# A change to a kernel

A Trainium2 kernel in Tile. Each change is traced through the code before it is run; then its result is given, and at the end why.

## The inputs

From the reference program:

~~~python
D_MODEL = 1024
BATCH = 1
SEQ = 512
DEPTH = 1
GRID_W = 64
CTX_LEN = 256
EPS = 1e-6
N_MOD = 6
HG_HEADS = 8
HG_DK = 128
HG_DV = 128
HG_WIDTH = HG_HEADS * HG_DK
HG_CHUNK = 32
CONV_WIDTH = D_MODEL
CONV_K = 3
N_HEADS = 16
N_KV_HEADS = 4
HEAD_DIM = 64
GQA_GROUP = N_HEADS // N_KV_HEADS
ATTN_WIDTH = N_HEADS * HEAD_DIM
KV_WIDTH = N_KV_HEADS * HEAD_DIM
Q_BLOCK = 128
ROPE_THETA = 10000.0
ATTN_SCALE = HEAD_DIM ** -0.5
N_BRANCHES = 3
IN_SPLITS = (HG_WIDTH,) * 5 + (CONV_WIDTH,) * 3 + (ATTN_WIDTH, KV_WIDTH, KV_WIDTH) + (D_MODEL,) * N_BRANCHES
IN_WIDTH = 5 * HG_WIDTH + 3 * CONV_WIDTH + ATTN_WIDTH + 2 * KV_WIDTH + N_BRANCHES * D_MODEL
N_EXPERTS = 16
EXPERT_FF = 1024
CAPACITY_FACTOR = 2
DEPTH_2 = 2
N_MIXERS = 2
N_LAYERS_A = (DEPTH_2 + 1) // 2
N_LAYERS_B = DEPTH_2 // 2
MLA_HEADS = 8
QK_NOPE = 128
QK_ROPE = 64
V_DIM = 128
Q_LORA = 384
KV_LORA = 256
SWA_HEADS = 16
SWA_KV_HEADS = 4
SWA_HEAD_DIM = 64
WINDOW = 128
D_FF = 4 * D_MODEL
BLOCK_Q = 128
def setup_inputs(seed=0):
    out = dict(first_inputs(seed))
    for name, value in second_inputs(seed + 1).items():
        if name != "x":
            out[name + "_2"] = value
    return out
def setup_inputs(seed=0):
    import zlib
    import numpy as np
    out = dict(_drawn_inputs(seed))
    spreads = {}
    factors = {'ctx': 6.885,
     'c_ctx': 2.835,
     'norm2_g': 2.966,
     'hg_norm_g': 4.711,
     'q_norm_g': 8.0,
     'k_norm_g': 8.0,
     'g_mix_2': 6.463,
     'mla_g_q_2': 8.0,
     'mla_g_kv_2': 8.0,
     'swa_b_qkv_2': 8.0,
     'swa_sinks_2': 145.909,
     'swa_b_o_2': 31.294}
    for name, (base, spread) in spreads.items():
        noise = np.random.default_rng([zlib.crc32(name.encode()), seed]).standard_normal(out[name].shape)
        drawn = base * np.exp(spread * noise) if base else spread * noise
        out[name] = jnp.asarray(drawn.astype(out[name].dtype))
    for name, factor in factors.items():
        out[name] = (out[name] * factor).astype(out[name].dtype)
    return out
~~~

## The kernel

This version passes the check below. Parts that the changes do not touch are left out, as marked.

~~~python
from contextlib import ExitStack
from itertools import islice
import numpy as np
import concourse.bass as bass
import concourse.tile as tile
from concourse import mybir
from concourse._compat import with_exitstack
F32 = mybir.dt.float32
F32R = mybir.dt.float32r
I32 = mybir.dt.int32
U8 = mybir.dt.uint8
AF = mybir.ActivationFunctionType
OP = mybir.AluOpType
AX = mybir.AxisListType
PSUM = bass.MemoryType.PSUM
D = 1024
S = 512
CTX = 256
ALL, HALVES = slice(0, S), (slice(0, S // 2), slice(S // 2, S))
KT = 8
# ... lines 21 to 27 stand in the diff
    f = np.float32
    rows = S // 64
    row = np.repeat(np.arange(rows), 64).astype(f)
    col = np.tile(np.arange(64), rows).astype(f)
    inv = np.power(f(10000.0), -np.arange(0, 32, 2, dtype=f) / f(32)).astype(f)
    ang = np.concatenate([row[:, None] * inv, col[:, None] * inv], axis=-1).astype(f)
    p = np.arange(128)
    pair = (p % 64) // 2
    rope = np.stack([np.cos(ang.astype(np.float64)).astype(f)[:, pair].T,
                     np.sin(ang.astype(np.float64)).astype(f)[:, pair].T], axis=1)
    perm = np.zeros((128, 2, 128), f)
    for m in range(128):
        perm[m ^ 1, 0, m] = -1.0 if m % 2 == 0 else 1.0
        perm[m ^ 32, 1, m] = -1.0 if (m % 64) < 32 else 1.0
    sel = np.zeros((128, 128), f)
    for q in range(128):
        sel[q, q % 32] = 1.0
    dist = 128 + p[:, None] - np.arange(256)[None, :]
    dist = np.where((dist >= 0) & (dist < 128), dist, 1e32).astype(f)
    inv2 = np.power(f(10000.0), -np.arange(32, dtype=f) / f(32)).astype(f)
    s = np.arange(32)
    masks = [(((s[:, None] // m) ^ (s[None, :] // m)) == 1) for m in (16, 8, 4, 2, 1)]
    masks = np.concatenate([np.tile(x, (4, 1)) for x in masks], axis=1).astype(f)
    eye = np.tile(np.eye(32, dtype=f), (4, 1))
    big = np.concatenate([sel, eye, inv2[p % 32][:, None], (p % 64 + 1)[:, None], perm.reshape(128, -1),
                          dist, rope.reshape(128, -1)], axis=1).astype(f)
    return np.ascontiguousarray(big), np.ascontiguousarray(masks)
N_FEW = 128 + 32 + 2
N_BIG = N_FEW + 256 + 256
class Flow:
    def __init__(self, k, raw_bufs=3, part_bufs=3):
        self.k = k
        self.plan = []
        self.pos = self.loaded = self.parted = 0
        self.nraw, self.nparts, self.bufs = raw_bufs, part_bufs, part_bufs
        self.raw, self.parts = {}, {}
        self.engines = ("act", "dve")
    def add(self, key, w, pieces, rows=None):
        self.plan.append((key, w, pieces, rows))
    def load(self):
        nc, k = self.k.nc, self.k
        _, w, pieces, rows = self.plan[self.loaded]
        r0, r1 = rows or (0, w.shape[0])
        kt = (r1 - r0) // 128
        t = k.p_raw.tile([128, kt, 128], F32, tag="raw", name="raw", bufs=self.nraw)
        o = 0
        for c0, n in pieces:
            nc.sync.dma_start(t[:, :, o:o + n], w[r0:r1, c0:c0 + n].rearrange("(k p) f -> p k f", p=128))
            o += n
        assert o == 128
        self.raw[self.loaded] = t
        self.loaded += 1
    def part(self, pool=None):
        k = self.k
        pool, bufs = (pool, 1) if pool else (k.p_raw, self.bufs)
# ... lines 83 to 93 left out
        self.parts[self.parted] = (hi, lo)
        self.parted += 1
    def fill(self, parts=True):
        n, there = len(self.plan), self.loaded
        more = True
        while more:
            more = False
            if self.parted < self.loaded and (self.parted < there or self.parted <= self.pos):
                if len(self.parts) < (self.nparts if parts is True else parts):
                    self.part()
                    more = True
            if self.loaded < n and self.loaded - self.parted < self.nraw:
                self.load()
                more = True
# ... lines 108 to 114 left out
class Kernel:
    def __init__(self, ctx, tc, I, out):
        self.ctx, self.tc, self.nc, self.I, self.out = ctx, tc, tc.nc, I, out
        nc = self.nc
        ctx.enter_context(tc.manual_schedule())
        self.pc = ctx.enter_context(tc.tile_pool(name="const", bufs=1))
# ... lines 121 to 152 left out
    def turn_bank(self):
        return self.p_turn.tile([128, S], F32, tag="tr", name="tr", bufs=2)
    def pool(self, es, name, bufs=1, **kw):
        return es.enter_context(self.tc.tile_pool(name=name, bufs=bufs, reuse_waits="tile", **kw))
    def pad(self, pool, n):
        pool.tile([128, n // 4], F32, name="pad")
    def ps(self, n=S, name="mm"):
# ... lines 160 to 168 left out
    def first_constants(self, pin):
# ... lines 170 to 172 left out
        self.ident = self.pc.tile([128, 128], F32, name="ident")
        self.ts(self.ident, jp, 0.0, None, OP.is_equal)
# ... lines 175 to 209 left out
        nc, I = self.nc, self.I
# ... lines 211 to 225 left out
    def vectors(self, pin, name, items):
# ... lines 227 to 239 left out
        def turn():
            ps = self.ps(128, "vt")
            nc.tensor.transpose(ps, st, self.ident)
# ... lines 243 to 247 left out
    def condition_vectors(self, pin):
        I = self.I
        self.v = {}
        return self.vectors(pin, "vec0", [("c", I["c"][0], 1), ("c_ctx", I["c_ctx"], 1), ("c_2", I["c_2"][0], 1)])
    def first_vectors(self, pin):
        I = self.I
# ... lines 254 to 257 left out
        I, pin = self.I, self.p_first
# ... lines 259 to 272 left out
    def first_mods(self, pool, bufs):
        w = self.I["ada_w"][0]
        loads, held = [], []
        def load():
            k = len(loads)
            if k < KT:
                t = pool.tile([128, KT, 2, 128], F32, tag="modw", name="modw", bufs=bufs)
                for q in range(2):
                    c = slice(q * D + k * 128, q * D + k * 128 + 128)
                    self.nc.sync.dma_start(t[:, :, q], w[:, c].rearrange("(k p) f -> p k f", p=128))
                loads.append(t)
        def products(k):
            t, ps = loads[k], self.ps(256, "mod")
# ... lines 286 to 291 left out
        def sums(k):
            sb, ps = held.pop(0), self.ps(256, "mod")
# ... lines 294 to 297 left out
        return load, products, sums
    def mod_load(self, pool, tag, bufs, queue):
# ... lines 300 to 302 left out
        queue.dma_start(t, w[:, j * 128:j * 128 + 256].rearrange("(k p) f -> p k f", p=128))
        return i, j, t
    def modulate(self, pool, n, bufs, bank, cuts=1, late=2):
        held, ready, left, now = [], [], [n], []
        def more():
            if left[0] and len(ready) < bufs:
                left[0] -= 1
                ready.append(self.mod_load(pool, "modw", bufs, self.nc.sync))
        def finish():
            i, j, c, s = held.pop(0)
            ps = bank()
            for q in range(2):
                self.mm(ps[:, q * 128:(q + 1) * 128], s[:, q * 128:(q + 1) * 128], self.mean[D])
            self.stt(self.mods[i][:, j:j + 2, c:c + 1], ps.rearrange("p (q c) -> p q c", c=128)[:, 0:2, 0:1],
                     -2.0 * D, self.mod_bias[i][:, j:j + 2, None], OP.mult, OP.add)
        def products(i, j, t, k0, k1, sb):
            c = 2 if i else 0
            for k in range(k0, k1):
                w, x = t[:, k, :], self.cs[:, k, c:c + 1]
                if k:
                    self.stt(sb, w, x, sb, OP.mult, OP.add)
                else:
                    self.ts(sb, w, x, None, OP.mult)
            if k1 == KT:
                held.append((i, j, c, sb))
        def take():
            if now:
                a, *rest = now.pop()
                b = a + KT // cuts
                products(*rest[:3], a, b, rest[3])
                if b < KT:
                    now.append((b, *rest))
                return
            if held and (len(held) == late or not ready and not left[0]):
                finish()
            more()
            if ready:
                sb = pool.tile([128, 256], F32, tag="modsum", name="modsum", bufs=late)
                now.append((0, *ready.pop(0), sb))
                if bufs > 1:
                    take()
        for _ in range(bufs - 1):
            more()
        return take
# ... lines 347 to 350 left out
    def rstd(self, pool, ps, n=S, tag="rstd", bufs=2):
# ... lines 352 to 354 left out
    def rstd_in(self, y, t, ps, eps=None):
        col, eps = (self.eps2, EPS * EPS) if eps else (self.eps, EPS)
        self.act(y, ps, AF.Ln, scale=-2.0, bias=col)
# ... lines 358 to 362 left out
    def tokens_in(self, pool):
        nc, I = self.nc, self.I
        self.xt = []
        for t in range(6):
            x = pool.tile([128, D], F32, name=f"xt{t}")
            src = I["x"][0, t * 128:(t + 1) * 128, :] if t < 4 else I["ctx"][0, (t - 4) * 128:(t - 3) * 128, :]
            nc.sync.dma_start(x, src)
            self.xt.append(x)
    def tokens_norm(self, pool):
# ... lines 372 to 374 left out
        def squares(t):
            a, b = self.xt[t:t + 2]
# ... lines 377 to 380 left out
        def scale(t):
            a, b = self.xt[t:t + 2]
# ... lines 383 to 397 left out
    def tokens_turned(self, k, pool, P):
        nc = self.nc
        x = pool.tile([128, S + CTX], F32, tag="xn", name="xn", bufs=2)
        for t0, n, e in ((0, S, "act"), (4, CTX, "dve")):
            ps = P["tr"].tile([128, S], F32, tag="tr", name="tr")[:, 0:n]
            for t in range(n // 128):
                nc.tensor.transpose(ps[:, t * 128:(t + 1) * 128], self.xt[t0 + t][:, k * 128:(k + 1) * 128], self.ident)
            self.copy(x[:, t0 * 128:t0 * 128 + n], ps, e)
        return x
    def split(self, pool, src, n=S, tag="h", bufs=None, e=("act", "pool")):
# ... lines 408 to 410 left out
        self.copy(hi, src, e[0])
        self.tt(lo, src, hi.bitcast(F32), OP.subtract, e[1])
# ... lines 413 to 428 left out
    def start(self, ph, phc, pin, P):
        nc, f = self.nc, self.flow
        vec0 = self.condition_vectors(pin)
        bufs = 4
        load, mod_products, mod_sums = self.first_mods(pin, bufs)
        self.first_constants(pin)
        self.tokens_in(pin)
        load()
        self.first_tables()
        vec1 = self.first_vectors(pin)
        for _ in range(3):
            f.load()
            load()
# ... lines 442 to 453 left out
        slabs, done = [], [0, 0, 0]
        def products(end):
            for i, (hi, lo) in enumerate(slabs):
                for k in range(done[i], end):
# ... lines 458 to 461 left out
                done[i] = end
        for k in range(KT):
# ... lines 464 to 467 left out
            if k + 1 < KT:
                load()
# ... lines 470 to 475 left out
            elif k == 4:
                for _ in range(3):
                    f.load()
# ... lines 479 to 490 left out
    def more(self):
# ... lines 492 to 511 left out
        ps = self.ps(S, key[0])
# ... lines 513 to 536 left out
            pp = p.tile([128, 2, S], F32, tag=f"P{d}", name="P", bufs=2)
# ... lines 538 to 558 left out
        ps = self.product(("u6", j), self.h)
# ... lines 560 to 565 left out
        ps = self.product(("q", j), self.h)
# ... lines 567 to 573 left out
        ps = self.product(("u7", j), self.h)
# ... lines 575 to 587 left out
        ps = self.product(("g", j), self.h)
# ... lines 589 to 604 left out
        ps = self.product(("u5", j), self.h)
# ... lines 606 to 613 left out
    def transposed(self, src, dst, n, e="act"):
        for a in range(0, n, 4):
            b = min(n, a + 4)
            ps = self.ps(S, "tr") if a else self.turn_bank()
            for i in range(a, b):
                self.nc.tensor.transpose(ps[:, (i - a) * 128:(i - a + 1) * 128], src[:, i * 128:(i + 1) * 128],
                                         self.ident)
# ... lines 621 to 667 left out
            s = ss[d] = p.tile([128, 4, C], F32, tag=f"S{d}", name="S", bufs=1)
# ... lines 669 to 765 left out
    def mixers(self, P):
        a = self.pd.tile([8, 128, S], F32, name="a_dram")
        b = self.pd.tile([8, 128, S], F32, name="b_dram")
        with ExitStack() as es:
            P["p"] = self.pool(es, "hgrn")
            cores, st = [], None
            for j in range(10):
# ... lines 773 to 788 left out
                if j == 1:
                    self.more()
# ... lines 791 to 793 left out
    def kv_plan(self):
# ... lines 795 to 797 left out
        for j in range(EARLY):
            self.flow.add(("gate", 1, j), w, [(10752 + j * 128, 128)])
# ... lines 800 to 823 left out
    def attn_kv(self, P):
# ... lines 825 to 828 left out
        self.gates = {i: self.pd.tile([n, 128, S], F32, name=f"gates{i}") for i, n in ((1, EARLY), (2, 8))}
# ... lines 830 to 885 left out
        for j in range(EARLY):
            ps = self.product(("gate", 1, j), self.h)
            yield
            t = p.tile([128, S], F32, tag="ag", name="gate", bufs=1)
# ... lines 890 to 899 left out
    def attn_keys(self, pk):
# ... lines 901 to 906 left out
        def load(i):
            x = new("k_raw")
            for s in range(2):
                for o in range(2):
                    nc.scalar.dma_start(x[64 * o:64 * o + 64, s], self.k_dram[i, 64 * s:64 * s + 64])
            raw.append(x)
# ... lines 913 to 920 left out
        def values():
# ... lines 922 to 925 left out
        return lambda: load(0), parts, lambda: load(1), values
    def attn_order(self):
        return [("gate", 2, 0), ("gate", 2, 1), ("aq", 2), ("aq", 3), ("gate", 2, 2), ("aq", 4), ("gate", 2, 3),
                ("aq", 5), ("gate", 2, 4), ("aq", 6), ("aq", 7), *(("gate", 2, j) for j in range(5, 8))]
# ... lines 930 to 933 left out
    def attn_products(self, P, keys, then):
        for key in keys:
            hi, lo = self.flow.next(key)
            other = key in (("aq", 1), ("gate", 2, 1))
# ... lines 938 to 953 left out
        ps = P["tr"].tile([128, S], F32, tag="tr", name="q_st")
# ... lines 955 to 960 left out
        ps = P["tr"].tile([128, S], F32, tag="tr", name="q_rot")
        self.rotate(raw, ps, 0, self.rope_cos, self.rope_sin, p.tile([128, S], F32, tag="rot", name="rot", bufs=1))
# ... lines 963 to 966 left out
    def attn_heads(self, p, P, qs, extra, out):
# ... lines 968 to 988 left out
        def turn(i, b):
# ... lines 990 to 993 left out
            for c in range(4):
                s, kt = divmod(4 * b + c, 6)
                nc.tensor.transpose(ps[:, c * 128:(c + 1) * 128], probs[i, s][0][:, kt * 128:(kt + 1) * 128],
                                    self.ident)
            self.copy(flat[:, b * S:(b + 1) * S], ps, "dve" if b == 1 else "act")
        def values(i):
# ... lines 1000 to 1011 left out
        for i in range(35):
# ... lines 1013 to 1027 left out
            if i >= 3:
                values(i - 3)
        return c
    def attention(self, pout):
        nc = self.nc
        with ExitStack() as es:
            p = self.pool(es, "attn")
            P = self.banks(es, 1, sc=2, tr=2, o=1)
            nc.scalar.preload_act_table_set(EXP_LN)
            self.flow.engines = ("act", "pool")
            qs = [{} for _ in range(8)]
            live = []
            def then(key, ps):
                kind, *_, j = key
                if kind == "gate":
                    t = p.tile([128, S], F32, tag="gate", name="gate", bufs=1)
                    self.act(t, ps, AF.Copy)
                    nc.sync.dma_start(self.gates[2][j], t)
                else:
                    live.append(self.attn_q(j, ps, p, P, qs[j]))
                    next(live[-1])
            first = self.attn_products(P, [("aq", 0), ("aq", 1)], then)
            more = self.attn_products(P, self.attn_order(), then)
            def extra(i, at):
                next(more, None)
                if at == 2:
                    for g in live[-2:]:
                        next(g, None)
            def steps(g, n):
                for _ in range(n):
                    next(g, None)
            steps(first, 10)
            steps(live[0], 2)
            steps(first, 4)
            steps(more, 2)
            steps(live[1], 1)
            steps(more, 1)
            steps(live[0], 1)
            steps(more, 2)
            steps(live[1], 1)
            steps(more, 2)
            steps(live[0], 2)
            steps(more, 6)
            steps(live[1], 1)
            steps(more, 1)
            return self.attn_heads(p, P, qs, extra, pout)
    def merge_plan(self, i):
        I = self.I
        wp = I[("w_proj_a", "w_proj_b", "w_proj_c")[i]][0]
        gate = lambda j: self.flow.add(("gate", i, j), I["w_in"][0], [(9728 + i * 1024 + j * 128, 128)])
# ... lines 1078 to 1085 stand in the diff
        return [*range(EARLY, 8), *range(EARLY)] if i == 1 else range(8)
    def merge(self, i, parts, y, p, work={}, done=None, take=None):
        s = {}
        stored = [j for j in self.merge_order(i) if i and j < self.gates[i].shape[0]]
        loads = iter(stored)
        def gate(j, ps=None):
            s[j] = p.tile([128, S], F32, tag="sg", name="sg", bufs=2 if i == 2 else 3)
            self.act(s[j], ps or self.product(("gate", i, j), self.h), AF.Sigmoid)
        def load():
# ... lines 1095 to 1101 stand in the diff
        for j, ps in zip(early, first):
            gate(j, ps)
        load()
        if i == 2:
            load()
        for n, j in enumerate(self.merge_order(i)):
            if j in stored:
                self.act(s[j], s[j], AF.Sigmoid)
            elif j not in early:
                gate(j)
                if take and n % 4:
                    take()
            ps = self.product(("proj", i, j), parts)
            if i == 1:
                self.tt(y[j], s[j], ps, OP.mult)
            else:
                self.tt(s[j], s[j], ps, OP.mult)
                self.tt(y[j], y[j], s[j], OP.add)
            s.pop(j)
            if n in work:
                work[n]()
            if n or i == 2:
# ... lines 1124 to 1130 stand in the diff
            x = p.tile([128, S], F32, tag="ld", name="ld", bufs=8)
            self.nc.scalar.dma_start(x, src[k])
            out.append(x)
    def branch_parts(self, src, pool):
        hi, lo = [], []
        for k in range(8):
            a, b = self.split(pool, src[k], tag=f"br{k}", e=("act", "dve"))
            hi.append(a)
            lo.append(b)
        return hi, lo
# ... lines 1141 to 1171 stand in the diff
                first = ps
                take()
                continue
            if j > 1:
                take()
            if j == 1:
                turn(0)
                turn(1)
                done(0, first)
            if j < 7:
                turn(j + 1)
            done(j, ps)
            if j == 1:
                take()
    def norm(self, bank, weights=None):
        weights = weights or [(lambda k: self.ones32, self.mean[D])]
        part = [bank() for _ in weights]
        held, sums = {}, {}
        new = lambda name: self.pn.tile([128, S], F32, tag="nx", name=name, bufs=5)
        def add(k, c):
            for i, (w, _) in enumerate(weights):
                g = 32 * ((k + 2 * i) % 4)
                self.mm(part[i][g:g + 32, c], w(k), held[k][:, c], k < 4, k >= 4 or k == 3)
        def tile(k, c=ALL):
            if k in (2, 4, 6):
                for i in [i for i in held if i < k]:
                    add(i, ALL)
                    held.pop(i)
            if k == KT - 1:
                add(KT - 2, c)
                if c != HALVES[1]:
                    squares(c)
            else:
                square(k, c)
        def square(k, c):
            if k not in held:
                held[k] = new("nsq")
            self.act(held[k][:, c], self.x[k][:, c], AF.Square)
        def squares(c):
            sums[c.start] = [new("npart") for _ in part]
            for i, (ps, x) in enumerate(zip(part, sums[c.start])):
                self.act(x[:, c], ps[:, c], AF.Copy)
                if i == 0:
                    square(KT - 1, c)
        def total(c=ALL):
# ... lines 1217 to 1219 left out
            tot = [bank()[:, c] for _ in weights]
# ... lines 1221 to 1230 left out
    def halves(self, total, gain):
        c = HALVES[0]
        y = self.norm_rstd(next(total(c))[0])
        early = [self.scaled(k, c, gain, y) for k in range(2)]
# ... lines 1235 to 1240 left out
        return [(c, y, early), (HALVES[1], other(), [])]
# ... lines 1242 to 1245 left out
    def first_products(self, ph, gain, shift, ys, keys, banks=()):
        parts = self.h = tuple([ph.tile([128, S], F32R, name=f"h{k}{n}") for k in range(KT)] for n in "hl")
        slabs = [self.flow.next(k, False) for k in keys]
        outs = [self.ps(S, k[0]) for k in keys[len(banks):]] + list(banks)
        def split(k, c, x):
# ... lines 1251 to 1260 left out
        after = None
        for n, (c, y, early) in enumerate(ys):
            y, xs = (after if n else y), list(early)
            for k in range(KT):
                while len(xs) < min(k + 2, KT):
                    xs.append(self.scaled(len(xs), c, gain, y))
                split(k, c, xs[k])
# ... lines 1268 to 1275 left out
    def loads_ahead(self, early):
        I = self.I
        n = sum(EXPERT_BUFS)
        buffers = iter([(early, "ew", EXPERT_BUFS[0])] * EXPERT_BUFS[0])
        def more_buffers(pools, last):
            nonlocal buffers, once
            left, once = list(buffers), last
            order = [(p, "ew", m) for p, m in zip((early, *pools), EXPERT_BUFS) for _ in range(m)]
# ... lines 1284 to 1287 left out
        def send():
            nonlocal sent
            sent += 1
            for pr, m, k in islice(plan, 1):
                pool, tag, bufs = next(buffers)
                t = pool.tile([128, 2, 1024], F32, tag=tag, name="ew", bufs=bufs)
                src = I[m][0, 2 * pr:2 * pr + 2]
                if (pr, m) == (7, "w_down"):
                    t = t.rearrange("p e (k f) -> p e k f", k=4)
                    q, h = divmod(k, 2)
                    for e in range(2):
                        self.nc.sync.dma_start(t[:, e], src[e, h * S:(h + 1) * S, q * 256:(q + 1) * 256].rearrange(
                            "(k r) f -> r k f", k=4))
                else:
                    self.nc.sync.dma_start(t, src[:, k * 128:(k + 1) * 128, :].rearrange("e r f -> r e f"))
# ... lines 1303 to 1310 left out
    def router(self, pool):
        nc, I, p = self.nc, self.I, self.pxs
# ... lines 1313 to 1333 left out
        def turn(k):
            ps = self.P["tr"].tile([128, 4, 128], F32, tag="tr", name="tok_t")
            for t in range(4):
                nc.tensor.transpose(ps[:, t, :], self.x[k][:, t * 128:(t + 1) * 128], self.ident)
            for i in range(2):
                self.copy(tok[i][:, :, k * 128:(k + 1) * 128], ps[:, 2 * i:2 * i + 2], "act" if k % 2 else "dve")
        def tile(k):
            if k == 1:
                weights()
            if k and k % 2 == 0:
                add(k - 2, k - 1)
                turn(k - 2)
                turn(k - 1)
            held[k] = self.pn.tile([128, S], F32, tag="nx", name="rsq", bufs=5)
            self.act(held[k], self.x[k], AF.Square)
# ... lines 1349 to 1381 left out
    def route(self, p, ph, gain, shift, bias, tok, sums, score, send):
# ... lines 1383 to 1391 left out
        for i, e in enumerate(("act", "dve")):
            at = self.ps(S // 2, "affT")
            for t in range(2):
                nc.tensor.transpose(at[0:16, t * 128:(t + 1) * 128], aff[:, 2 * i + t, :], self.ident)
            self.copy(affT[:, i * 256:(i + 1) * 256], at[0:16], e)
        parts = []
# ... lines 1398 to 1417 left out
        for t in range(4):
            nc.tensor.transpose(sl[:, t, :], slot[:, t * 128:(t + 1) * 128], self.ident[32:48, 32:48])
# ... lines 1420 to 1442 left out
    def place_slots(self, p, pr):
        nc = self.nc
        pick = self.pn.tile([128, S], F32, tag="nx", name="pick", bufs=5)[:, 0:128]
        for r in (0, 32):
            nc.vector.tensor_copy(pick[r:r + 16].rearrange("p (a b) -> p a b", b=64),
                                  self.ident[r:r + 16, r + 2 * pr:r + 2 * pr + 2, None].to_broadcast([16, 2, 64]))
        ps = self.ps(S, "sl_rep")
# ... lines 1450 to 1452 left out
        ps = self.ps(S, "af_rep")
# ... lines 1454 to 1456 left out
        nc.vector.scalar_tensor_tensor(junk, ps, 1.0, hot.bitcast(F32), op0=OP.mult, op1=OP.mult, accum_out=w)
        return hot, w
    def experts(self, turns, ew, gain, shift, bias, tok, sums, score):
        nc = self.nc
        mods = self.mods[0]
        send, take = self.send_load, self.take_load
        with ew as es:
# ... lines 1464 to 1493 left out
            for pr in range(8):
# ... lines 1495 to 1519 left out
                for b in range(2):
                    ps = self.ps(S, "hidT")
                    for i in range(4):
                        c = (4 * b + i) * 128
                        nc.tensor.transpose(ps[:, i * 128:(i + 1) * 128], hid[:, c:c + 128], self.ident)
# ... lines 1525 to 1546 left out
            bank = [P["gu"].tile([128, 2, S], F32, tag="gu", name="gu") for _ in range(2)]
            bank = [bank[i][:, q, :] for q in range(2) for i in range(2)]
            stat, total = self.norm(lambda: bank.pop(0), weights)
# ... lines 1550 to 1552 left out
            def down(q, h):
# ... lines 1554 to 1558 left out
            def split(q):
# ... lines 1560 to 1573 left out
            for q in range(4):
                down(q, 0)
                if q:
                    add(q - 1)
                if self.flow.loaded < self.flow.nraw:
                    self.flow.load()
                down(q, 1)
                split(q)
# ... lines 1582 to 1590 left out
    def two_weights(self):
# ... lines 1592 to 1598 left out
        last = self.pt.tile([128, 128], F32, name="g2_128")
        self.pad(self.pt, 128)
        self.ts(last, self.mean[D], t[:, KT - 1:KT], None, OP.mult)
        return [(lambda k: w[:, k, :], last), (lambda k: self.ones32, self.mean[D])]
# ... lines 1603 to 1607 left out
    def mla_plan(self):
        I, f = self.I, self.flow
# ... lines 1610 to 1615 left out
        for h in range(8):
            for name in self.mla_order(h):
                src, *c = {"kn": (ukv, (h * 256, 128)), "vn": (ukv, (h * 256 + 128, 128)), "qn": (uq, (h * 192, 128)),
                           "qr": (uq, (h * 192 + 128, 64), (h * 192 + 320, 64))}[name]
                f.add((name, h), src, c)
        for j in range(8):
            f.add(("mo", j), I["mla_w_o_2"][0], [(j * 128, 128)])
    def mla_order(self, h):
        return ("kn", "vn", "qr", "qn") if h == 0 else ("kn", "qn", "vn") if h % 2 else ("qr", "kn", "qn", "vn")
    def load_positions(self):
        src = self.I["positions_2"]
        self.positions = self.pt.tile([128, S], I32, tag="sin2", name="posi")
        self.nc.scalar.dma_start(self.positions, bass.AP(tensor=src.tensor, offset=src.offset, ap=[[0, 128], [1, S]]))
    def position_tables(self):
        nc = self.nc
        new = lambda name: self.pn.tile([128, S], F32, tag="nx", name=name, bufs=5)
        pi = self.positions
        ang = new("ang")
        nc.vector.tensor_copy(ang, pi)
        self.ts(ang, ang, self.invf, None, OP.mult)
        tau = 2.0 * np.pi
        c1 = 6.28125
        c2 = float(np.float32(tau - c1))
        c3 = float(tau - c1 - c2)
        big = 12582912.0
        out = []
        for name, quarter in (("cos2", 0.25), ("sin2", 0.0)):
            n = new("turns")
            r = self.pt.tile([128, S], F32, tag=name, name=name)
            self.ts(n, ang, float(1.0 / tau), quarter, OP.mult, OP.add)
            self.ts(n, n, big, None, OP.add)
            self.ts(n, n, -big, None, OP.add)
            self.stt(r, n, -c1, ang, OP.mult, OP.add)
            self.stt(r, n, -c2, r, OP.mult, OP.add)
            self.stt(r, n, -c3, r, OP.mult, OP.add)
            if quarter:
                self.ts(r, r, float(np.pi / 2), None, OP.add)
            self.ts(r, r, 3.1415925, -3.1415925, OP.min, OP.max)
            self.act(r, r, AF.Sin)
            out.append(r)
        return out
    def mla(self, gain, y12, y1):
        mods = self.mods[1]
        with ExitStack() as es:
            with ExitStack() as e1:
                pk = self.pool(e1, "mla_keep")
                e2 = e1.enter_context(ExitStack())
                ph, p = self.pool(e2, "mla_h"), self.pool(e2, "mla_in")
                P = self.banks(es, 3, sc=2, o=1)
# ... lines 1665 to 1672 stand in the diff
                def extra(s):
                    nonlocal y1
                    if s == 1:
                        y1 = y1()
                    if 3 <= s < 3 + KT:
                        k = s - 3
                        self.stt(self.x[k], self.x[k], g[:, k:k + 1], y1, OP.mult, OP.mult)
                parts, begun = self.mla_heads(p, P, kr, cq, ckv, cos, sin, po, extra)
            self.flow.engines = ("act", "dve")
            with ExitStack() as e1:
                bank = lambda: P["o"].tile([128, S], F32, tag="o", name="mod")
                take = self.modulate(self.pool(e1, "modw"), MODS["latent"], 4, bank)
                stat, total = self.norm(self.turn_bank)
                def done(j, ps, c=ALL):
                    x = self.x[j][:, c]
                    self.stt(x, ps, mods[:, 16 + j, 2:3], x, OP.mult, OP.add)
                    stat(j, c)
                return self.all_rest("mo", parts, begun, done, total, lambda: self.ff_gain(0), take)
    def latents(self, pair, p, pk, P, cos, sin, modulate):
        raw, sq, st, out = {}, {}, {}, []
        def take(key, ps):
            raw[key] = p.tile([128, S], F32, name="lat_%s%d" % key)
            self.act(raw[key], ps, AF.Copy)
            sq[key] = p.tile([128, S], F32, tag="lsq", name="lsq", bufs=3)
            self.act(sq[key], ps, AF.Square)
        def stat(name, i, n):
            if i == 0:
                st[name] = P["sc"].tile([128, S], F32, tag="sc", name="lst")
            self.mm(st[name], self.mean[n * 128], sq.pop((name, i)), i == 0, i == n - 1)
        def parts(name, n, between=lambda: None):
            y = self.rstd(p, st.pop(name), tag="lrstd", bufs=1)
            between()
            gain = self.v["g_q" if name == "dq" else "g_kv"]
            out = ([], [])
            for c in range(n):
                x = raw[name, c]
                self.stt(x, x, gain[:, c:c + 1], y, OP.mult, OP.mult)
                a, b = self.split(pk, x, tag=f"{name}{c}", e=("act", "dve"))
                out[0].append(a)
                out[1].append(b)
            return out
        def lin(key):
            ps = self.ps()
            self.lin(self.flow.next(key), [(ps, *self.h)])
            return ps
        take(("dkv", 0), pair[0])
# ... lines 1719 to 1724 stand in the diff
        ckv = parts("dkv", 2)
        modulate()
        stat("dq", 0, 3)
        ps = lin(("dq", 2))
        stat("dq", 1, 3)
        take(("dq", 2), ps)
        modulate()
        (hi, lo), ps = self.flow.next(("kr", 0)), self.ps()
        for i in range(KT):
            self.mm(ps, hi[:, i, :], self.h[0][i], i == 0, False)
            self.mm(ps, hi[:, i, :], self.h[1][i], False, False)
            self.mm(ps, lo[:, i, :], self.h[0][i], False, i == KT - 1)
            if i == 3:
                stat("dq", 2, 3)
        x = pk.tile([128, S], F32, name="kr")
        def between():
            self.act(x, ps, AF.Copy)
            self.flow.fill()
        modulate()
        cq = parts("dq", 3, between)
        modulate()
        t = pk.tile([128, S], F32, name="kr_rot")
        def keys():
            self.rotate(x, self.turn_bank(), 1, cos, sin, t)
            return self.split(pk, x, tag="kr", e=("act", "dve"))
        return ckv, cq, keys
    def mla_in(self, h, p, P, cq, ckv, cos, sin, st, last):
        x = at = None
        if h % 2:
            st["qr"] = last["qr"]
        def product(name, src, e="act"):
            ps = self.ps()
            self.lin(self.flow.next((name, h)), [(ps, *src)])
            n = {"qr": 1, "vn": 1}.get(name, 2)
            x = p.tile([128, S], F32, tag=name, name=name, bufs=n)
            if name[0] == "q":
                self.act(x, ps, AF.Copy, scale=float(192 ** -0.5))
            else:
                self.copy(x, ps, e)
            return x
        for i, name in enumerate(self.mla_order(h)):
            if name == "vn":
                v = product("vn", ckv, "dve")
# ... lines 1768 to 1771 left out
            if x is not None:
                if i == at + 1:
                    t = p.tile([128, S], F32, tag="rot", name="rot", bufs=1)
                    self.rotate(x, self.turn_bank(), 1, cos, sin, t)
# ... lines 1776 to 1788 left out
    def mla_heads(self, p, P, kr, cq, ckv, cos, sin, po, extra):
        nc = self.nc
        st = [{} for _ in range(8)]
        probs, turned, outs, parts, live = {}, {}, [], ([], []), []
# ... lines 1793 to 1811 left out
        def turn(s):
# ... lines 1813 to 1816 left out
            ps = self.turn_bank()
            for k in range(i + 1):
                nc.tensor.transpose(ps[:, k * 128:(k + 1) * 128], e[:, k * 128:(k + 1) * 128], self.ident)
            self.copy(turned[h][:, 0:i + 1, i * 128:(i + 1) * 128],
                      ps[:, 0:(i + 1) * 128].rearrange("p (a b) -> p a b", b=128), "act")
        def values(h):
# ... lines 1823 to 1844 left out
        for s in range(35):
# ... lines 1846 to 1858 left out
            if s >= 6 and s % 4 == 2:
                values((s - 6) // 4)
# ... lines 1861 to 1878 left out
    def lin_part(self, slab, ps, parts, i, c=ALL):
# ... lines 1880 to 1883 left out
    def all_rest(self, name, parts, held, done, total, gain, take=lambda: None):
        f, two = self.flow, []
        for j in range(KT):
            if j < 6:
# ... lines 1888 to 1892 left out
                done(j, ps)
# ... lines 1894 to 1896 left out
        for c in HALVES:
            for j, slab in two:
# ... lines 1899 to 1908 left out
                done(j, ps, c)
# ... lines 1910 to 1921 left out
    def swa(self, gain, ys):
        nc = self.nc
        mods = self.mods[2]
        with ExitStack() as es:
            with ExitStack() as e1:
                pk, ph, p = self.pool(e1, "swa_keep"), self.pool(e1, "swa_h"), self.pool(e1, "swa")
                sink = pk.tile([128, 16], F32, name="sink")
                src = self.I["swa_sinks_2"]
                nc.sync.dma_start(sink, bass.AP(tensor=src.tensor, offset=src.offset, ap=[[0, 128], [1, 16]]))
# ... lines 1931 to 1940 left out
            with ExitStack() as e1:
                p = self.pool(e1, "swa_out")
                stat, total = self.norm(self.turn_bank)
                bo = self.v["b_o"]
                def done(j, ps, c=ALL):
# ... lines 1946 to 1950 left out
                return self.all_rest("so", parts, begun, done, total, lambda: self.ff_gain(1))
    def swa_keys(self, first, pk, P):
# ... lines 1953 to 1958 left out
        for c, ps in enumerate(first):
            take(ps, 8 + c)
        ps = self.ps()
# ... lines 1962 to 1966 left out
        def last():
            self.transposed(x[3], vt[:, :, 128:256], 4)
        self.swa_last = last
# ... lines 1970 to 1972 left out
        ps = self.ps()
# ... lines 1974 to 1982 left out
        self.act(x, ps, AF.Identity, scale=0.125, bias=bq[:, j:j + 1])
# ... lines 1984 to 1987 left out
    def swa_heads(self, p, P, bq, kd, vt, sink, po):
        nc = self.nc
        st = [{} for _ in range(8)]
        probs, turned, o, parts, live, slope = {}, {}, {}, ([], []), [], {}
# ... lines 1992 to 2023 left out
        def turn(i):
# ... lines 2025 to 2027 left out
            ps = self.turn_bank().rearrange("p (s k q) -> p s k q", s=2, k=2)
            for s in range(2):
                for k in range(2 - n, 2):
                    nc.tensor.transpose(ps[:, s, k, :], e[:, s, k * 128:(k + 1) * 128], self.ident)
            self.copy(w[:, :, 2 - n:, :], ps[:, :, 2 - n:, :], "act")
        def values(i):
# ... lines 2034 to 2061 left out
        for i in range(36):
# ... lines 2063 to 2072 left out
            if i >= 4:
                values(i - 4)
# ... lines 2075 to 2082 left out
        I, f = self.I, self.flow
# ... lines 2084 to 2092 left out
    def ff(self, l, gain, ys):
        mods = self.mods[1 + l]
        with ExitStack() as es:
            p = self.pool(es, "ff")
            eh = es.enter_context(ExitStack())
            ph = self.pool(eh, "ff_h", side="right")
            P = self.banks(es, 4, mod=1)
            take = lambda: None
            self.flow.engines = ("act", "dve")
            if not l:
                bank = lambda: P["mod"].tile([128, S], F32, tag="mod", name="mod")
                take = self.modulate(p, MODS["ff"], 2, bank, 2)
            first = self.first_products(ph, gain, mods[:, 24:32, 2], ys, [("f1", l, 0, i) for i in range(3)])
            for half in range(2):
                parts = ([], [])
                def keep(ps):
# ... lines 2109 to 2112 left out
                    a, b = self.split(p, r, tag=f"u{i}", bufs=1, e=("act", "dve"))
# ... lines 2114 to 2134 left out
                if half:
                    eh.close()
                    tile, total = self.result(es) if l else self.norm(self.turn_bank)
# ... lines 2138 to 2168 left out
    def result(self, es):
        nc = self.nc
        p = self.pool(es, "result")
        src = self.I["g_final_2"]
        g = p.tile([128, D], F32, name="g_row")
        nc.scalar.dma_start(g, bass.AP(tensor=src.tensor, offset=src.offset, ap=[[0, 128], [1, D]]))
# ... lines 2175 to 2179 left out
        def turn(k, tokens):
            c = slice(k * 128, (k + 1) * 128)
            ps = self.turn_bank().rearrange("p (a b) -> p a b", b=128)
            a, b = tokens.start, tokens.stop
            for t in range(a, b):
                nc.tensor.transpose(ps[:, t, :], self.x[k][:, t * 128:(t + 1) * 128], self.ident)
# ... lines 2186 to 2188 left out
        def tile(k, c=ALL):
            if held:
                turn(held.pop(), slice(0, 4))
            if k < KT - 1:
                held.append(k)
        def total(c):
            a, b = c.start // 128, c.stop // 128
            turn(KT - 1, slice(a, b))
            v, y, t, s = (m[:, a:b, i] for i in range(4))
            nc.vector.tensor_reduce(m[:, a:b, 3:4], ss[:, a:b], axis=AX.X, op=OP.add)
            self.ts(v, s, 1.0 / D, EPS, OP.mult, OP.add)
            self.act(y, v, AF.Ln)
            self.act(y, y, AF.Exp, scale=-0.5)
            self.tt(t, y, y, OP.mult)
            self.stt(t, t, -0.5, v, OP.mult, OP.mult)
            self.stt(y, t, 1.5, y, OP.add, OP.mult)
            for i in range(a, b):
                if i % 2:
                    self.act(rows[:, i, :], rows[:, i, :], AF.Copy, scale=m[:, i, 1:2])
                else:
                    self.ts(rows[:, i, :], rows[:, i, :], m[:, i, 1:2], None, OP.mult)
                (nc.scalar if i % 2 else nc.sync).dma_start(self.out[0, i * 128:(i + 1) * 128, :], rows[:, i, :])
        return tile, total
    def run(self):
        tc = self.tc
        self.pd = self.ctx.enter_context(tc.tile_pool(name="dram", bufs=1, space=bass.MemoryType.DRAM))
        with ExitStack() as e1:
            eh = e1.enter_context(ExitStack())
            self.p_first = self.pool(eh, "first", side="right")
            self.open_flow(e1, self.plan_1)
            ph = self.pool(eh, "h1", side="right")
            with ExitStack() as ec:
                phc = self.pool(ec, "hc", side="right")
                P = self.banks(ec, 2, z=1, tr=2, g=2)
                self.p_turn = P["tr"]
                with ExitStack() as e2:
                    self.start(ph, phc, self.pool(e2, "in"), P)
                a, b = self.mixers(P)
            py = self.pool(eh, "y", side="right")
            ek = e1.enter_context(ExitStack())
            pk = self.pool(ek, "keys")
            y = [py.tile([128, S], F32, name=f"y{j}") for j in range(8)]
            with ExitStack() as e2:
                pl, pm, p = self.pool(e2, "ld"), self.pool(e2, "branch"), self.pool(e2, "merge")
                P = self.banks(e2, 4, mod=1)
                bank = lambda: P["mod"].tile([128, S], F32, tag="mod", name="mod")
                take = self.modulate(p, MODS["merge"], 2, bank)
                ta, tb = [], []
# ... lines 2237 to 2249 stand in the diff
                    x.append(z)
            with ExitStack() as e2:
# ... lines 2252 to 2259 stand in the diff
            e5 = self.ctx.enter_context(ExitStack())
            self.pxs = self.pool(e5, "xs", side="right")
            ew = ExitStack()
            with ExitStack() as e2:
                P = self.P = self.banks(e2, 3, st=2, tr=2, mod=1)
                p = self.pool(e2, "modw")
                tile, routed = self.router(p)
                bank = lambda: P["mod"].tile([128, S], F32, tag="mod", name="mod")
                take = self.modulate(p, MODS["out"], 2, bank)
                self.loads_ahead(self.pool(ew, "ew0", side="right"))
                self.mixer_out(parts, p, tile, take)
                self.pad(self.px, 160)
                routed = routed()
        e4 = self.ctx.enter_context(ExitStack())
        ys = self.experts(e4, ew, *routed)
        e5.close()
        self.p_turn = self.ctx.enter_context(tc.tile_pool(name="ps_turn", bufs=2, space=PSUM, reuse_waits="tile"))
        y = self.mla(*ys)
        e4.close()
        y = self.ff(0, *y)
        y = self.swa(*y)
        self.ff(1, *y)
    def plan_1(self):
        for j in range(8):
            self.mixer_plan(j)
        self.kv_plan()
        self.merge_plan(1)
        self.merge_plan(0)
        self.attn_plan()
        self.merge_plan(2)
        self.out_plan()
    def plan_2(self):
        for l in range(2):
            (self.swa_plan if l else self.mla_plan)()
            self.ff_plan(l)
@with_exitstack
def kernel_body(ctx: ExitStack, tc: tile.TileContext, I, out):
    Kernel(ctx, tc, I, out).run()
_INS = ['x', 'c', 'ctx', 'c_ctx', 'ada_w', 'ada_b', 'norm1_g', 'norm2_g', 'w_in', 'hg_norm_g', 'conv_w',
        'q_norm_g', 'k_norm_g', 'w_proj_a', 'w_proj_b', 'w_proj_c', 'w_out', 'router_w', 'w_gate', 'w_up',
        'w_down', 'final_norm_g', 'c_2', 'positions_2', 'w_ada_2', 'b_ada_2', 'g_mix_2', 'g_mlp_2',
        'mla_w_dq_2', 'mla_g_q_2', 'mla_w_uq_2', 'mla_w_dkv_2', 'mla_g_kv_2', 'mla_w_ukv_2', 'mla_w_o_2',
        'swa_w_qkv_2', 'swa_b_qkv_2', 'swa_sinks_2', 'swa_w_o_2', 'swa_b_o_2', 'w_ff1_2', 'w_ff2_2',
# ... lines 2303 to 2326 left out
~~~

## The check

Each version is built for the chip and then run in the instruction-level simulator with its race detector on. The run must end, and the outputs must be finite and agree with the reference within bounds. A version can fail by a data race, a semaphore race, a deadlock, NaN or inf, wrong values, a read of memory that it has not written, or a refusal by the build. The simulator fills memory that was never written with NaN and refuses most reads of bytes that still belong to an earlier tile. Tile gives a tile its slot at its first write; tiles of one tag take their slots in the order in which the code first writes them, while other ready work may be reordered; a deadlock over slots is found when the kernel is built.

## Change 1, to the kernel above

~~~diff
--- before.py
+++ after.py
@@ -21,7 +21,7 @@
 EPS = 1e-6
 NEG = -1e30
 EARLY = 6
-MODS = {"merge": 19, "last": 2, "out": 6, "down": 3, "latent": 6, "ff": 28}
+MODS = {"merge": 18, "last": 2, "out": 6, "down": 4, "latent": 6, "ff": 28}
 EXPERT_BUFS = 6, 4
 EXP_LN = "natural_log_exp_and_others"
 def shape_constants():
@@ -1078,8 +1078,11 @@
         if i == 1:
             for j in range(EARLY, 8):
                 gate(j)
+        if i == 0:
+            gate(0)
+            gate(1)
         for j in self.merge_order(i):
-            if i == 0:
+            if i == 0 and j > 1:
                 gate(j)
             self.flow.add(("proj", i, j), wp, [(j * 128, 128)])
     def merge_order(self, i):
@@ -1095,7 +1098,7 @@
             for j in islice(loads, 1):
                 s[j] = p.tile([128, S], F32, tag="sg", name="sg", bufs=2 if i == 2 else 3)
                 self.nc.sync.dma_start(s[j], self.gates[i][j])
-        early = (range(1), range(EARLY, 8), ())[i]
+        early = (range(2), range(EARLY, 8), ())[i]
         first = [self.product(("gate", i, j), self.h) for j in early[:1]]
         parts = parts()
         first += [self.product(("gate", i, j), self.h) for j in early[1:]]
@@ -1124,7 +1127,7 @@
                 load()
             if done:
                 done(y[j])
-            if take and not (i == 1 and n == 3 or i == 2 and n % 2):
+            if take and not (i == 1 and n in (1, 3)):
                 take()
     def loaded(self, src, p, out, n=8):
         for k in range(len(out), len(out) + n):
@@ -1141,31 +1144,31 @@
     def out_plan(self):
         for j in range(8):
             self.flow.add(("out", j), self.I["w_out"][0], [(j * 128, 128)])
+    def input_loads(self, pool):
+        src = self.I["x"][0].rearrange("(t p) f -> p t f", p=128)
+        self.xt = {}
+        def load(j, queue):
+            self.xt[j] = pool.tile([128, 4, 128], F32, tag="xt", name="xt", bufs=4)
+            getattr(self.nc, queue).dma_start(self.xt[j], src[:, :, j * 128:(j + 1) * 128])
+        self.load_x = load
     def mixer_out(self, parts, p, tile, take):
         nc = self.nc
         self.x = []
-        src = self.I["x"][0].rearrange("(t p) f -> p t f", p=128)
-        xt = []
-        def load(j):
-            xt.append(p.tile([128, 4, 128], F32, tag="xt", name="xt", bufs=4))
-            nc.sync.dma_start(xt[j], src[:, :, j * 128:(j + 1) * 128])
         def turn(j):
             ps = self.ps()
             for t in range(4):
-                nc.tensor.transpose(ps[:, t * 128:(t + 1) * 128], xt[j][:, t, :], self.ident)
+                nc.tensor.transpose(ps[:, t * 128:(t + 1) * 128], self.xt[j][:, t, :], self.ident)
             x = self.px.tile([128, S], F32, name=f"res{j}")
             self.act(x, ps, AF.Copy)
             self.x.append(x)
         def done(j, ps):
             self.stt(self.x[j], ps, self.mods[0][:, 16 + j, 0:1], self.x[j], OP.mult, OP.add)
             tile(j)
-        for j in range(3):
-            load(j)
         for j in range(8):
             ps = self.ps()
             self.lin(self.flow.next(("out", j)), [(ps, *parts)])
-            if j + 3 < 8:
-                load(j + 3)
+            if j + 4 < 8:
+                self.load_x(j + 4, "sync")
             if j >= KT - EXPERT_BUFS[0]:
                 self.send_load()
             if j == 0:
@@ -1665,8 +1668,7 @@
                 g = self.v["final_norm_g"]
                 pair = self.first_products(ph, gain, mods[:, 0:8, 2], [(ALL, y12, [])], [("dkv", 0), ("dkv", 1)])
                 cos, sin = self.turns
-                bank = lambda: P["o"].tile([128, S], F32, tag="o", name="mod")
-                take = self.modulate(p, MODS["down"], 3, bank)
+                take = self.modulate(p, MODS["down"], 3, self.turn_bank)
                 ckv, cq, kr = self.latents(pair, p, pk, P, cos, sin, take)
                 e2.close()
                 po, p = self.pool(es, "mla_o", side="right"), self.pool(e1, "mla")
@@ -1719,6 +1721,7 @@
         take(("dkv", 1), pair[1])
         stat("dkv", 0, 2)
         stat("dkv", 1, 2)
+        modulate()
         take(("dq", 0), lin(("dq", 0)))
         modulate()
         take(("dq", 1), lin(("dq", 1)))
@@ -2237,13 +2240,14 @@
                 self.loaded(b, pl, tb)
                 load, parts, second, values = self.attn_keys(pk)
                 more = lambda: self.loaded(a, pl, ta, 2)
-                self.merge(1, lambda: self.branch_parts(tb, pm), y, p,
-                           {0: load, 1: more, 2: more, 3: parts, 4: more, 5: more, 6: second}, take=take)
-                self.merge(0, lambda: self.branch_parts(ta, pm), y, p, {1: parts, 3: values}, take=take)
+                self.merge(1, lambda: self.branch_parts(tb, pm), y, p, {n: more for n in (0, 2, 4, 6)}, take=take)
+                self.merge(0, lambda: self.branch_parts(ta, pm), y, p,
+                           {0: load, 2: parts, 3: second, 5: parts, 6: values}, take=take)
             c = self.attention(self.pool(eh, "c", side="right"))
             self.flow.engines = ("act", "dve")
             ek.close()
             pw = self.pool(e1, "wout")
+            self.input_loads(self.pool(e1, "input"))
             parts = ([], [])
             def split(y):
                 for x, z in zip(parts, self.split(pw, y, tag=f"y{len(parts[0])}", e=("act", "dve"))):
@@ -2252,8 +2256,9 @@
                 p = self.pool(e2, "merge")
                 P = self.banks(e2, 4, mod=1)
                 bank = lambda: P["mod"].tile([128, S], F32, tag="mod", name="mod")
-                take = self.modulate(p, MODS["last"], 2, bank)
-                self.merge(2, lambda: self.branch_parts(c, p), y, p, done=split, take=take)
+                take = self.modulate(p, MODS["last"], 1, bank)
+                self.merge(2, lambda: self.branch_parts(c, p), y, p,
+                           {n: lambda j=n - 2: self.load_x(j, "sync") for n in range(2, 6)}, done=split, take=take)
             eh.close()
             self.px = self.pool(self.ctx, "resid", side="right")
             self.pn = self.pool(self.ctx, "norm", side="right")
~~~

### Trace

1. The hunks, in order.
 - MODS: "merge" 19 to 18, "down" 3 to 4. The other entries are unchanged.
 - `merge_plan`: for i == 0, gates 0 and 1 are planned before the loop.
 - `merge`, `early`: `range(1)` becomes `range(2)` for i == 0, so two "mm" banks wait for `gate`.
 - `merge`, last line: the tail `take()` is skipped for i == 1 at n in (1, 3). i == 2 no longer skips odd n.
 - `input_loads`/`mixer_out`: the "xt" tiles (4 slots of 2 KiB) move to a pool "input". Tiles 0 to 3 load earlier and the look-ahead goes from 3 to 4.
 - `mla`: the bank for "down" becomes `self.turn_bank` (tag "tr", 2 banks).
 - `latents`: one more `modulate()`.
 - `run`: new work tables for merges 1 and 0; "input" pool; "last" uses bufs 1; merge 2 calls `load_x`.

2. MODS total. Before: 19+2+6+3+6+28 = 64. After: 18+2+6+4+6+28 = 64. The same set of column pairs is produced, provided each `modulate` closure finishes all of its items.

3. How many `take()` calls does a closure need with bufs 2, cuts 1, late 2? One `more()` runs at creation. Take 1: `held` is empty, `more()` loads, item 1 goes into `now`, and the recursive `take()` under `if bufs > 1` runs `products` for k 0..7. At `k1 == KT` it runs `held.append`. Take 2 does item 2, and `held` has 2. Take 3: `len(held) == late`, so `finish()` writes item 1, then item 3 is multiplied. Take n leaves items n-1 and n in `held`. Take n+1 finishes n-1 and starts nothing. Take n+2 meets `not ready and not left[0]` and finishes n. The need is n + 2.

4. Does that count agree with the passing code? "merge" was 19, so 21 takes are needed. Merge 1: 8 trips less n == 3 gives 7. Its j are all early (6, 7) or stored (0 to 5), so the inner `take()` is never reached. Merge 0: `early` was {0}, so the inner take ran at n = 1, 2, 3, 5, 6, 7 (n % 4 nonzero), 6 calls, plus 8 at the tail. 7+6+8 = 21, exact. "down" with 3 had five `modulate()` calls, also 3+2. "out" with 6 has 1+1+6 = 8. The rule holds at all three sites.

5. The changed "merge" count. 18 items need 20 takes. Merge 1 tail: n = 0, 2, 4, 5, 6, 7, so 6. Merge 0: `early = range(2)`, so `elif j not in early` is reached for j = 2..7. `if take and n % 4` passes for n = 2, 3, 5, 6, 7, so 5. The tail gives 8. Sum: 6+5+8 = 19, one short.

6. Can the missing take be elsewhere? The `work` entries (`more`, `load`, `parts`, `second`, `values`) come from `loaded` and `attn_keys`, neither of which receives `take`. The body of `merge` is complete between the printed code and the diff. After merge 0, `take` is rebound by "last", with its own `held`.

7. The end by hand. Take 17 loads item 18 (`left[0]` is 0) and multiplies item 17. Take 18 finishes 16 and multiplies 18, leaving 17 and 18 in `held`. Take 19 finishes 17. Item 18 stays in `held` with its products summed in "modsum". Its `finish()` never runs, so `self.stt(self.mods[i][:, j:j + 2, c:c + 1], ...)` is not issued for it.

8. Does a later closure write that pair? `mod_load` takes the next (i, j); its lines are left out. Totals of 64 both before and after, and exact counts in the passing code, show that each load is a distinct pair. Item 18 has been loaded, so "last" starts at item 19. The pair is not revisited.

9. Is the pair read? 64 pairs are 128 columns: 48 each for `mods[1]` and `mods[2]`, and 32 for `mods[0]` beyond the 16 of `first_mods`. All six modulation vectors per block feed reads such as `mods[:, 0:8, 2]`, `mods[:, 16 + j, 2:3]` and `self.mods[0][:, 16 + j, 0:1]`. Which columns are item 18 rests on left-out lines, but every pair belongs to a used vector. The read meets bytes that nothing wrote. An initial fill of `mods` is not printed; were there one, the values would be wrong instead.

10. "last" with bufs 1 and 2 items: take 1 loads and starts, take 2 multiplies, take 3 loads and starts, take 4 multiplies, takes 5 and 6 finish. Merge 2 gives 8 tail takes, and takes 7 and 8 find nothing. This closes. "down" needs 4+2 = 6 and `latents` now has six calls. Closes.

11. Weight order for merge 0. Planned: gate 0, gate 1, proj 0, proj 1, gate 2, proj 2. Consumed: `early[:1]` is gate 0, then gate 1, then proj 0 and proj 1, then gate 2 and proj 2. They match. The two held banks fit the four of `self.banks(e2, 4, mod=1)`, as the two of merge 1 do.

12. Work tables. `more` runs 4 times by 2, giving the 8 `ta` tiles. The "ld" slots are freed by `branch_parts(tb, pm)` ahead of the loop. In merge 0 the order load, parts, second, parts, values keeps each load before its `parts`.

13. "xt" slots. `load_x(0)` to `load_x(3)` run at n = 2..5 of merge 2, before `mixer_out`. At j = 0 `load_x(4)` takes slot 0, freed by `turn(0)` at j = 1. Could the sync queue block the weights that `out 1` needs before `turn(0)`? The flow keeps up to three raw slabs loaded ahead, and the old code already issued xt 4 on sync before `turn(0)`. No cycle is seen, though `next` is left out. Space: "input" adds 8 KiB, and "modw" in merge 2 loses one 8 KiB slot (8 × 256 × 4 bytes).

14. The "down" bank. `turn_bank` yields a [128, 512] fp32 tile, one 2 KiB bank, written by `self.mm` and read by `stt` on VectorE, which may read PSUM by the Trainium skill's page "PSUM — Partial Sum Buffer". The users follow each other in program order. Closes.

15. Weighing. The only fault found is the missing twentieth take, and Python's own count fixes it on every schedule: one pair of modulation columns is never written yet is read. The expected first sign is a read of unwritten memory, which the simulator holds as NaN, so a NaN report is the near alternative. The other hunks close.

Verdict before the run: it reads memory that it has not written, or goes out of bounds (chance of passing: 5 in 100).

### Result

The version read memory that it had not written, or went out of bounds.

~~~text
RuntimeError: Attempt to read data for sbuf tensor mods1_175 (id: 38) accessed memory that's uninitialized
~~~

## Trying a fix

Steps 5 to 9 found this: 19 takes serve 18 "merge" items, so one pair, likely in `mods1_175`, stays unwritten and is uninitialized at its read. Move that item from "merge" to "last": 17 items need 19 takes, and three with one buffer need merge 2's eight.

~~~diff
--- before.py
+++ after.py
@@ -22,5 +22,5 @@
 NEG = -1e30
 EARLY = 6
-MODS = {"merge": 18, "last": 2, "out": 6, "down": 4, "latent": 6, "ff": 28}
+MODS = {"merge": 17, "last": 3, "out": 6, "down": 4, "latent": 6, "ff": 28}
 EXPERT_BUFS = 6, 4
 EXP_LN = "natural_log_exp_and_others"
~~~

Merge 1 and merge 0 finish 17 items in 19 takes. With one buffer, "last" multiplies its items at takes 2, 4 and 6 and finishes them at 5, 7 and 8. The total stays 64, and the later closures start at the same item. No tile is enlarged. The remaining risk is a second fault that the first hid, since several lines are left out. Chance of passing: 88 in 100.

The patched version passed the check.

The run confirms that moving one pair from "merge" to "last" ends the unwritten read; the patched version was not run on a chip. It cures the fault: both closures now drain exactly, with 19 and 8 calls. It gives up one pair of the change's "merge" share and leaves no spare call in either. Dropping n == 1 from the tail skip would be another place. The "input" pool was not tested alone.

## Why change 1 failed

The deciding rule is a count that comes from the code's own `modulate`: a closure must get enough calls of `take()` to start its items and also to empty `held`. Before the change an exact match of calls to items protected these lines, with none to spare. A chip would be harmed too (not run): it would modulate with whatever bytes lay in those columns.

The trace in hindsight. Steps 5 and 7 decided it and hold. Steps 8 and 9 rested on left-out lines: `mod_load`'s choice of pair, and whether `mods` is filled at the start. The result settles the second for the bytes read: nothing had written them.

Step 10's two idle calls in merge 2 were where the patched version found room for a third item. Step 13 left `next` unseen. The patched version keeps the change's other lines, so the doubts about "xt" slots, weight order and the "down" bank end in a simulator pass only.

To carry over. When a change moves the calls that drive a hand-pumped pipeline such as `modulate`, or alters which trips reach them, recount the calls on every trip against the items plus the drain calls. In `modulate` with `cuts` 1, `late` 2 and at least two items, that is n + 2 for two or more buffers, and 2n + 2 for one, where loading and multiplying take separate calls. Other values of `cuts` or `late` need their own count.
